# A change to a kernel

A Trainium2 kernel in raw Bass. Each change is traced through the code before it is run; then its result is given, and at the end why.

## The inputs

From the reference program:

~~~python
D_MODEL = 1024
BATCH = 1
SEQ = 512
DEPTH = 2
HEAD_DIM = 64
N_HEADS = 16
DIL_WINDOWS = (128, 512, 2048)
DIL_RATES = (1, 4, 16)
N_DIL = 3
N_KV_HEADS = 2
CMP_STRIDE = 16
CMP_LEN = 32
CMP_HIDDEN = 128
SEL_BLOCK = 64
N_SELECT = 16
SLIDE_WINDOW = 512
D_FF = 2816
Q_BLOCK = 128
ROPE_THETA = 10000.0
EPS = 1e-6
DEPTH_2 = 1
D_MIX = D_MODEL
D_LRU = D_MIX // 2
D_CONV = D_MIX - D_LRU
LRU_HEADS = 8
LRU_HEAD_DIM = D_LRU // LRU_HEADS
LRU_CONV_WIDTH = 4
LRU_C = 8.0
LRU_A_MIN = 0.9
LRU_A_MAX = 0.999
CONV_GROUPS = 8
CONV_GROUP_DIM = D_CONV // CONV_GROUPS
CONF_KERNEL = 31
PEER_HEADS = 8
PEER_N_KEYS = 128
PEER_N_EXPERTS = PEER_N_KEYS ** 2
PEER_D_QUERY = 256
PEER_HALF = PEER_D_QUERY // 2
PEER_TOPK = 16
PEER_BLOCK = 128
_drawn_inputs = setup_inputs
def setup_inputs(seed=0):
    out = dict(first_inputs(seed))
    for name, value in second_inputs(seed + 1).items():
        if name != "x":
            out[name + "_2"] = value
    return out
def setup_inputs(seed=0):
    import zlib
    import numpy as np
    out = dict(_drawn_inputs(seed))
    spreads = {}
    factors = {'a_q_gain': 6.881,
     'a_k_gain': 7.149,
     'kv_norm_g': 4.644,
     'kv_k_gain': 8.0,
     'b_q_gain': 8.0,
     'lru_b_rg_2': 36.591,
     'lru_b_ig_2': 7.661,
     'conf_norm_g_2': 13.964,
     'conf_norm_b_2': 15.289,
     'beta_lru_2': 17.473,
     'beta_conv_2': 18.682,
     'ffn_norm_g_2': 15.642,
     'final_norm_g_2': 8.694,
     'mix_norm_g_2': 2.744}
    for name, (base, spread) in spreads.items():
        noise = np.random.default_rng([zlib.crc32(name.encode()), seed]).standard_normal(out[name].shape)
        drawn = base * np.exp(spread * noise) if base else spread * noise
        out[name] = __import__('jax').numpy.asarray(drawn.astype(out[name].dtype))
    for name, factor in factors.items():
        out[name] = (out[name] * factor).astype(out[name].dtype)
    return out
~~~

## The kernel

This version passes the check below. Parts that the changes do not touch are left out, as marked.

~~~python
import concourse.bass as bass
import numpy as np
from concourse import mybir
from contextlib import ExitStack
F32 = mybir.dt.float32
F32R = mybir.dt.float32r
BF16 = mybir.dt.bfloat16
U32 = mybir.dt.uint32
ALU = mybir.AluOpType
ACT = mybir.ActivationFunctionType
AX = mybir.AxisListType
P = 128
T = 512
D = 1024
# ... lines 15 to 22 left out
NB = T // P
# ... lines 24 to 39 left out
def scratch(k, ctx, name, shape, dt=F32):
    k.made += 1
    return ctx.enter_context(k.nc.sbuf_tensor(f"{name}_{k.made}", shape, dt))
def signals(k, ctx, prefix, names):
    made = {n: ctx.enter_context(k.nc.semaphore(prefix + n)) for n in names}
    ctx.callback(lambda: [k.nc.gpsimd.sem_clear(sem) for sem in made.values()])
    return made
def two_step(eng, count, body, start=0):
    pairs = count // 2
    if pairs > 1:
        with eng.Fori(0, pairs) as i:
            body(i, start)
            body(i, start + 1)
    else:
        for c in range(start, start + 2 * pairs):
            body(0, c)
    if count % 2:
        body(0, start + count - 1)
# ... lines 58 to 63 left out
def split_hi(k, i, c):
    if isinstance(i, int) and i * 2 + c >= N_SLABS:
        return
    k.nc.scalar.wait_ge(k.raw_in[c % 2], 16 * (i + c // 2 + 1))
    k.nc.scalar.wait_ge(k.slab_used, 2 * i + c + 1)
    k.nc.scalar.activation(k.whi[:, c % 2, :], k.raw[:, c % 2, :], ACT.Copy).then_inc(k.hi_in, 1)
def split_lo(k, i, c):
    if isinstance(i, int) and i * 2 + c >= N_SLABS:
        return
    nc = k.nc
    nc.vector.wait_ge(k.hi_in, 2 * i + c + 1)
    nc.vector.tensor_tensor(k.wlo[:, c % 2, :], k.raw[:, c % 2, :], k.whi[:, c % 2, :].bitcast(F32),
                            ALU.subtract).then_inc(k.raw_free, 1)
# ... lines 77 to 79 left out
    mm = k.nc.tensor.matmul
    hi, lo = k.whi[:, slot, col:col + m], k.wlo[:, slot, col:col + m]
    mm(out, hi, rhs_hi, start=start, stop=False)
    mm(out, hi, rhs_lo, start=False, stop=False)
    return mm(out, lo, rhs_hi, start=False, stop=stop)
def mm3_moving(k, out, x_hi, x_lo, slot, col, n, start, stop):
    mm = k.nc.tensor.matmul
    hi, lo = k.whi[:, slot, col:col + n], k.wlo[:, slot, col:col + n]
    mm(out, x_hi, hi, start=start, stop=False)
    mm(out, x_hi, lo, start=False, stop=False)
    return mm(out, x_lo, hi, start=False, stop=stop)
# ... lines 91 to 93 left out
class Ada:
    def __init__(self, k, ctx, base, ring=ADA_RING):
# ... lines 96 to 116 left out
        k, ve = self.k, self.k.nc.vector
# ... lines 118 to 122 left out
        k, ve = self.k, self.k.nc.vector
        ve.wait_ge(self.s["used"], 16 * i + 8 * half + 8 + self.ring)
        at = bass.ds(16 * i + 8 * (half + self.base), KT)
# ... lines 126 to 128 left out
    def gains(self, groups):
        k, ve = self.k, self.k.nc.vector
        ve.wait_ge(self.s["read"], groups)
        for g in range(self.base, self.base + groups):
            m = k.mod[:, 8 * g:8 * g + 8]
            if g in (9, 10):
                if g == 10:
                    ins = ve.scalar_tensor_tensor(k.gain[:, 48:56], m, 1.0, col(k, "kv_g", 0, 8), ALU.add, ALU.mult)
# ... lines 137 to 140 left out
            if kind == 1:
                ins = ve.scalar_tensor_tensor(k.gain[:, at:at + 8], m, 1.0, col(k, "norm_g", at, 8), ALU.add, ALU.mult)
# ... lines 143 to 148 left out
        par_in, const, ones = signals(k, ctx, "init_", ("par_in", "const", "ones")).values()
        ada = Ada(k, ctx, 0, 2 * KT)
        ring = scratch(k, ctx, "norm_ring", [P, 2, T])
        blk = ctx.enter_context(nc.Block(no_gpsimd_drain=True))
        @blk.sync
        def _(sp):
            sp.dma_start(k.h[:], d["x"]).then_inc(const, 16)
            sp.dma_start(k.cols[:], d["cols"]).then_inc(par_in, 16)
            sp.dma_start(k.ident[:], d["ident"]).then_inc(const, 16)
            sp.wait_ge(const, 32)
            sp.sem_inc(k.n["h"], KT)
            sp.wait_ge(k.init_in[11], 16)
            load_slab(k, sp, 0, 0)
            load_slab(k, sp, 0, 1)
        @blk.gpsimd
        def _(gp):
            ada.load_c(gp, d)
            for m in range(2 * KT):
                ada.load(gp, d, 0, m)
        @blk.scalar
        def _(act):
            ada.silu_c(act)
            for t in range(KT):
                norm_square(k, act, t, t, ring)
            norm_warm(k, act)
            norm_std(k, act)
            split_hi(k, 0, 0)
        @blk.tensor
        def _(pe):
            pe.sem_inc(k.slab_used, 2)
            pe.wait_ge(ones, 1)
            for t in range(KT):
                norm_sum(k, pe, t, ring)
# ... lines 182 to 217 left out
    for _ in range(count):
        k.nc.tensor.matmul(bank(k, b), x, w, start=True, stop=True)
# ... lines 220 to 225 left out
        last = k.nc.tensor.matmul(bank(k, SUM_BANK, 1, b), total[:, b * P:(b + 1) * P], k.ones[:, 0:1],
                                  start=b == 0, stop=b == NB - 1)
# ... lines 228 to 234 left out
        last = k.nc.tensor.matmul(bank(k, SUM_BANK, 1, b), ring[:, n % 2, b * P:(b + 1) * P], k.ones[:, 0:1],
                                  start=n == 0 and b == 0, stop=n == KT - 1 and b == NB - 1)
# ... lines 237 to 247 left out
    V = k.nc.vector
# ... lines 249 to 253 left out
        last = k.nc.tensor.matmul(bank(k, rb, P, b * P), k.r4[:, 1, b:b + 1].to_broadcast([P, P]), k.ident[:],
                                  start=True, stop=True)
    last.then_inc(k.n["r"], 1)
def norm_high(k, act, stage, shift, between=None):
    for t in range(KT):
        act.wait_ge(k.n["scaled"], KT * k.heads + t + 1)
        k.nc.scalar.activation(k.xh[:, t, :], stage[:, t % 2, :], ACT.Identity,
                               bias=0.0 if shift is None else shift[:, t:t + 1]).then_inc(k.n["hi"], 1)
        if t == 2 and between:
            between()
def norm_low(k, ve, stage, gain, shift, rb, permuted=False, between=None):
    V = k.nc.vector
    ve.wait_ge(k.n["r"], k.heads + 1)
    def scaled(t):
        if t > 1:
            ve.wait_ge(k.n["lo"], KT * k.heads + t - 1)
        src, r, dst = k.h[:, t, :], bank(k, rb), stage[:, t % 2, :]
        if permuted:
            src = src.rearrange("p (m r) -> p r m", r=4)
            r = r.rearrange("p (m r) -> p r m", r=4)
            dst = dst.rearrange("p (r m) -> p r m", r=4)
# ... lines 275 to 286 left out
def mm3_tile(k, pe, t, outs, slot, cols):
    mm = k.nc.tensor.matmul
# ... lines 289 to 294 left out
        last = mm(out, k.whi[:, slot, c:c + P], k.xl[:, t, :], start=False, stop=t == KT - 1)
    return last
def mm3_tile_moving(k, pe, t, outs, slot, c, n):
    mm = k.nc.tensor.matmul
# ... lines 299 to 305 left out
        last = mm(out, k.xl[:, t, r * P:(r + 1) * P], k.whi[:, slot, c:c + n], start=False, stop=t == KT - 1)
    return last
def stage_ffn(k, name, norm, gate, d=None, ada_base=None):
# ... lines 309 to 313 left out
    with ExitStack() as ctx:
        hh = scratch(k, ctx, "hid_hi", [P, FT, T], F32R)
        hl = scratch(k, ctx, "hid_lo", [P, FT, T], F32R)
        sil = scratch(k, ctx, "silu", [P, 2, T], F32)
        ada = None
# ... lines 319 to 326 stand in the diff
                for c in range(6):
                    body(3 * i, c, i)
# ... lines 329 to 331 left out
        def _(sp):
            two_step(sp, n_in + n_out, lambda i, c: load_slab(k, sp, i, c), f + 2)
        if ada:
            @blk.gpsimd
            def _(gp):
                ada.load_c(gp, d)
# ... lines 338 to 343 stand in the diff
                act.wait_ge(k.slab_used, 2 * i + f + c + 3)
                act.wait_ge(hid_lo, 2 * i + c + 1)
                nc.scalar.activation(sil[:, c % 2, :], bank(k, c % 2), ACT.Silu).then_inc(silu_ready, 1)
                act.wait_ge(prod_ready, 2 * i + c + 3)
# ... lines 348 to 452 left out
def bank(k, b, n=T, at=0):
    return k.ps[:, b * T + at:b * T + at + n]
# ... lines 455 to 462 left out
def stage_project_dilated(k, d, hf, norm, qkT, vt, vw, mask):
    nc = k.nc
    f = FIRST["qkv"] + 18 * hf
    with ExitStack() as ctx:
        def sb(name, shape, dt=F32):
            return scratch(k, ctx, name, shape, dt)
        sq, a, b = (sb("dp_" + n, [P, T]) for n in ("sq", "a", "b"))
# ... lines 470 to 472 left out
        rinv = sb("dp_rinv", [P, 8])
# ... lines 474 to 476 left out
        blk = ctx.enter_context(nc.Block(no_gpsimd_drain=True))
# ... lines 478 to 483 left out
        def _(sp):
            sp.dma_start(rope[:], d["rope_perm"]).then_inc(s["const"], 16)
            sp.dma_start(gains[:], d["gains"][:, 0:6, :]).then_inc(s["const"], 16)
            if hf == 0:
                sp.dma_start(k.h_dram, k.h[:].rearrange("p k t -> p (k t)")).then_inc(s["kept"], 16)
                sp.dma_start(mask[:], d["mask_dil"]).then_inc(s["kept"], 16)
            two_step(sp, 18, lambda i, c: load_slab(k, sp, i, c), f + 2)
            if hf == 0:
                sp.wait_ge(s["kept"], 32)
        @blk.gpsimd
        def _(gp):
            gp.wait_ge(s["freed"], 16)
            gp.dma_start(k.v_dram.rearrange("r m n -> m r n"), vt[:, 0, :, :]).then_inc(k.v_in, 16)
            gp.wait_ge(k.v_in, 208 * hf + 16)
            for n, (first, _, _) in enumerate(WINDOWS):
                for r in range(NB):
                    gp.dma_start(vw[HD * (r % 2):HD * (r % 2) + HD, n, r // 2, :], k.v_dram[r, first:first + 64, :]).then_inc(k.v_in, 16)
            gp.wait_ge(k.v_in, 208 * hf + 208)
        @blk.tensor
        def _(pe):
            pe.sem_inc(s["tr"], 4)
# ... lines 505 to 619 left out
        def sb(name, shape, dt=F32):
            return scratch(k, ctx, name, shape, dt)
# ... lines 622 to 627 left out
        blk = ctx.enter_context(nc.Block(no_gpsimd_drain=True))
# ... lines 629 to 637 left out
        def _(sp):
            if hf == 1:
                for a, x in ((0, k.xh), (1, k.xl)):
                    sp.dma_start(x[:, 0:4, :].rearrange("p k t -> p (k t)").bitcast(F32),
                                 k.h[:, 4 * a:4 * a + 4, :].rearrange("p k t -> p (k t)")).then_inc(s["back"], 16)
                sp.wait_ge(s["back"], 32)
# ... lines 644 to 784 left out
        blk = ctx.enter_context(nc.Block(no_gpsimd_drain=True))
        o = k.h[:].rearrange("p k t -> p (k t)").rearrange("p (r n) -> p r n", r=NB)
        @blk.sync
        def _(sp):
            if attention:
                sp.wait_ge(s["tr"], KT)
            if attention or saved:
                sp.dma_start(k.h[:].rearrange("p k t -> p (k t)"), k.h_dram).then_inc(s["h_back"], 16)
            for c in range(4):
                load_slab(k, sp, 0, f + 2 + c)
# ... lines 795 to 897 left out
        def sb(name, shape, dt=F32):
            return scratch(k, ctx, name, shape, dt)
# ... lines 900 to 905 left out
        sq, t, a, b, rot = (sb("kv_" + n, [P, NB, 2, HD]) for n in ("sq", "t", "a", "b", "rot"))
        st = sb("kv_st", [P, 2, 8])
# ... lines 908 to 911 left out
        blk = ctx.enter_context(nc.Block(no_gpsimd_drain=True))
# ... lines 913 to 1070 left out
        def sb(name, shape, dt=F32):
            return scratch(k, ctx, name, shape, dt)
        sq, a, b = (sb("nq_" + n, [P, T]) for n in ("sq", "a", "b"))
# ... lines 1074 to 1083 left out
        blk = ctx.enter_context(nc.Block(no_gpsimd_drain=True))
# ... lines 1085 to 1111 left out
        def _(gp):
            nc.gpsimd.memset(kcp[:], 0.0).then_inc(s["zero"], 1)
            nc.gpsimd.memset(vcb[:], 0.0).then_inc(s["zero"], 1)
            nc.gpsimd.memset(vz[:, 0:16 * P].rearrange("p (n a d) -> p n a d", a=2, d=HD)[:, :, 0, :], 0.0).then_inc(s["zero"], 1)
            nc.gpsimd.memset(vz[:, 16 * P:16 * P + HD], 0.0).then_inc(s["zero"], 1)
            gp.wait_ge(s["trc"], 8)
            for h in range(1, 4):
                own, _ = own_rows(h)
                nc.gpsimd.tensor_copy(qs[own, h, :, :], qT[own, :, h // 2, :]).then_inc(s["qhi"], 1)
            gp.wait_ge(s["qhi"], 3)
# ... lines 1122 to 1261 left out
def stage_attend_nsa(k, d, qT, gates, rs, kk, kc, vz, vcb, qs, causal, mcmp):
    nc = k.nc
    NC, G, PAIRS = 32, 2 * NH, NH // 2
    with ExitStack() as ctx:
        def sb(name, shape, dt=F32):
            return scratch(k, ctx, name, shape, dt)
# ... lines 1268 to 1277 left out
        blk = ctx.enter_context(nc.Block(no_gpsimd_drain=True))
# ... lines 1279 to 1299 left out
        def _(gp):
            for h in range(4, NH):
                own, _, src = queries(h)
                gp.wait_ge(s["s"], item(4 * ((h - 4) // 2) + 2 + h % 2, 3) + 1)
                gp.wait_ge(s["s"], item_c((h - 4) // 2) + 1)
                nc.gpsimd.tensor_copy(qs[own, h % 4, :, :], src).then_inc(s["qhi"], 1)
# ... lines 1306 to 1581 left out
    V = k.nc.vector
# ... lines 1583 to 1591 left out
    V = k.nc.vector
    n = [0]
    def step(ins):
        n[0] += 1
        ins.then_inc(mx["lam"], 1)
        ve.wait_ge(mx["lam"], n[0])
    ve.wait_ge(mx["ex"], 2)
    e, q, q2, acc, m = (ls[:, j, :] for j in (1, 2, 3, 4, 5))
# ... lines 1600 to 1611 left out
    V = k.nc.vector
# ... lines 1613 to 1615 left out
    for n, (tap, to, at, size) in enumerate(((0, 2, 0, T - 2), (1, 1, 0, T - 1), (3, 0, 1, T - 1))):
# ... lines 1617 to 1626 left out
        blk = ctx.enter_context(nc.Block(no_gpsimd_drain=True))
        @blk.sync
        def _(sp):
            two_step(sp, 8, lambda i, c: load_slab(k, sp, i, c), f + 2)
            for dst, name in consts:
                sp.dma_start(dst[:], d[name]).then_inc(mx["const"], 16)
# ... lines 1633 to 1651 left out
            def step(i, c):
                if c > 0:
                    split_hi(k, i, f + c + 1)
                act.wait_ge(k.slab_used, 2 * i + f + c + 3)
                nc.scalar.activation(z[:, bass.ds(4 * i + 2 * c, 2), :],
                                     bank(k, 2 * (c % 2), 2 * T).rearrange("p (a t) -> p a t", a=2), ACT.Copy)\
                    .then_inc(s["read"], 1)
# ... lines 1659 to 1719 left out
def stage_branches(k, z, y, glu, acc, diag, xc, wgt, gones, rows, sel, ls, mx):
    nc = k.nc
    with ExitStack() as ctx:
# ... lines 1723 to 1735 left out
        blk = ctx.enter_context(nc.Block(no_gpsimd_drain=True))
# ... lines 1737 to 1861 left out
        def _(ve):
# ... lines 1863 to 1948 left out
            scaled(3)
# ... lines 1950 to 1970 stand in the diff
    return 2 + 3 * (j // 2) + j % 2 if j < 14 else 8 + j
def peer_order(pq, u):
# ... lines 1973 to 1975 left out
    return made + list(u[14:])
# ... lines 1977 to 1983 stand in the diff
            return lambda name, shape, dt=F32: scratch(k, stack, name, shape, dt)
        sb = into(ctx)
        sel = sb("peer_sel", [P, NB, 3, P])
        ge_flat = sb("px_act", [P, 4 * TD])
# ... lines 1988 to 1997 stand in the diff
            keys = sb("pr_keys", [P, 16, P])
            qt = sb("pr_qt", [P, 2, 2, T])
            sc, sc2 = sb("pr_s", [P, 2, 2, NB, P]), sb("pr_s2", [P, 2, NB, P])
            v, ix, ixf = sb("pr_v", [P, NB, 2, 16]), sb("pr_ix", [P, NB, 2, 16], U32), sb("pr_ixf", [P, NB, 2, 16], BF16)
            cand, cand2 = sb("pr_c", [P, NB, PAIRS]), sb("pr_c2", [P, NB, PAIRS])
            top, pos = sb("pr_top", [P, NB, 16]), sb("pr_pos", [P, NB, 16], U32)
            part_u, part_f = sb("pr_pu", [P, 4, NB, 16], U32), sb("pr_pf", [P, 4, NB, 16], BF16)
# ... lines 2005 to 2044 stand in the diff
            if between:
                between()
# ... lines 2047 to 2052 left out
        def store_act(sp, j):
            sp.wait_ge(s["ug"], 2 * j + 2 + 4)
            sp.dma_start(k.act_dram[j], ge[:, j % 2].rearrange("p c t -> p (c t)")).then_inc(s["act_out"], 16)
# ... lines 2056 to 2074 stand in the diff
                j = keys_at.get(m - 3)
# ... lines 2076 to 2089 stand in the diff
            sp.dma_start(gain[:], d["fin_g"]).then_inc(s["gain"], 16)
            for n, r in enumerate(ORDER):
                sp.wait_ge(s["o"], n + 1)
                sp.dma_start(out[r * P:(r + 1) * P, :], ot[:, n % 2, :]).then_inc(s[f"out{n % 2}"], 16)
# ... lines 2094 to 2096 left out
        def _(gp):
            asked = [0]
            def load_act(j):
                gp.wait_ge(s["act_free"], j + 1 + 2)
                if j >= 2:
                    gp.wait_ge(s["prod"], 2 * j - 2)
                gp.dma_start(ai[:, j % 2].rearrange("p c t -> p (c t)"), k.act_dram[j]).then_inc(a_in[j % 2], 16)
# ... lines 2104 to 2130 stand in the diff
                    load_act(j + 3)
                if j % 2 == 0 and j // 2 + 2 < N_U // 2:
# ... lines 2133 to 2155 left out
        def keys_of(pe, h, j, i, n, between=None):
            slab_ready(k, i, n)
            for half in range(2):
                pe.wait_ge(s["ug"], 4 * h + 2 * j + half + 1)
                for kt in range(KT):
                    last = mm3(k, bank(k, 2 * (j % 2) + half, TD), n % 2, kt * 256 + half * P, k.xh[:, kt, 0:TD],
                               k.xl[:, kt, 0:TD], kt == 0, kt == KT - 1)
# ... lines 2163 to 2176 stand in the diff
            slot = (f + AT_V + j) % 2
            for r in ((2, 0, 1) if first else range(NBD)):
                if first and r < 2:
                    pe.wait_ge(s["ug"], 2 * (N_U - 2 + r) + 2 + 4)
                tok = slice(r * P, (r + 1) * P)
                for dh in range(2):
                    for half in range(2):
                        at = half * D + dh * T
                        hi, lo = gh[:, j % 2, half, tok], gl[:, j % 2, half, tok]
# ... lines 2186 to 2191 left out
            if not final:
                last.then_inc(k.slab_used, 1)
# ... lines 2194 to 2203 stand in the diff
                keys_of(pe, 2 * i, 2 * c, 3 * i, f + 2 + 3 * c)
                scores(pe, i, c + 1)
                keys_of(pe, 2 * i, 2 * c + 1, 3 * i, f + 3 + 3 * c)
            two_step(pe, 7, head)
            for j in PLAIN:
                keys_of(pe, 0, j, 0, f + 8 + j)
                if j == PLAIN[0]:
                    pe.wait_ge(s["qc"], HEADS)
# ... lines 2212 to 2238 stand in the diff
            two_step(pe, N_U - TAIL_AT - 2, lambda i, c: keys_of(pe, i, c, i, f + 8 + c), TAIL_AT + 2)
            pe.wait_ge(s["htc"], 2 * NBD)
# ... lines 2241 to 2244 left out
        def _(act):
# ... lines 2246 to 2256 left out
            def gelu(h, j, i, n, half):
                if half == 0:
                    act.wait_ge(s["u"], 2 * h + j + 1)
                    act.wait_ge(s["act_free"], 2 * h + j + 1)
                else:
                    act.wait_ge(k.slab_used, 2 * i + n + 3)
                A(ge[:, j % 2, half, :], bank(k, 2 * (j % 2) + half, TD), ACT.Gelu_apprx_tanh).then_inc(s["ug"], 1)
# ... lines 2264 to 2283 stand in the diff
                    if half == 0 and not (isinstance(h, int) and 2 * h + j < 2):
                        act.wait_ge(k.slab_used, 2 * h + f + AT_V + j + 1)
# ... lines 2286 to 2292 stand in the diff
                split_hi(k, 3 * i, n + 1)
                query_copy(3 * i, c + 1, n)
# ... lines 2295 to 2301 left out
            for j in PLAIN:
                split_hi(k, 0, f + 8 + j + 1)
                if j == PLAIN[1]:
                    act.wait_ge(s["ht3"], 1)
# ... lines 2306 to 2349 stand in the diff
            his(0, 0)
            gelus(0, 63, 0, f + 8 + 63)
            def gelu_rows(at, n):
                act.wait_ge(s["row_used"], at + n)
                A(wts[:, at:at + n], dots[:, at:at + n], ACT.Gelu_apprx_tanh).then_inc(s["gelu"], 1)
            gelu_rows(0, P)
            def value_step(h, j):
                split_hi(k, h, f + AT_V + j + 1)
                his(h, j + 1)
# ... lines 2359 to 2366 left out
        def _(ve):
            V = nc.vector
            made = [0]
            def link(i, c, ins):
                made[0] += 1
                ins.then_inc(s["ch"], 1)
                ve.wait_ge(s["ch"], STEPS * (2 * i + c + 2) + made[0])
# ... lines 2374 to 2423 left out
            def names_and_gates(i, c):
# ... lines 2425 to 2433 left out
                for j in range(2):
                    which = part_f[:, j].rearrange("p r n -> p (r n)").unsqueeze(2).to_broadcast([P, NB * 16, 16])
# ... lines 2436 to 2439 left out
                    link(i, c, V.tensor_reduce(sel[:, :, j, bass.ds(32 * i + 16 * c, 16)], pr[:], AX.X, ALU.add))
# ... lines 2441 to 2478 stand in the diff
                V.scalar_tensor_tensor(acc, row_of(n), wts[:, bass.ds(turns * ROWS * i + n - P, 1)], acc,
                                       ALU.mult, ALU.add).then_inc(s["row_used"], 1)
            def weigh(at, n, count):
                ve.wait_ge(s["gelu"], count)
                V.tensor_tensor(wts[:, at:at + n], wts[:, at:at + n], sel[:, NBD, 2, at:at + n], ALU.mult).then_inc(s["w"], 1)
            def lows(h, j):
                for half in range(2):
                    V.wait_ge(s["hi"], 4 * h + 2 * j + half + 1)
                    V.tensor_tensor(gl[:, j % 2, half, :], pd[:, half, :], gh[:, j % 2, half, :].bitcast(F32),
# ... lines 2488 to 2494 stand in the diff
            def head(i, c):
# ... lines 2496 to 2504 left out
            split_lo(k, 0, f + 8 + PLAIN[0] + 1)
# ... lines 2506 to 2540 stand in the diff
                split_lo(k, 2 * i, f + AT_V + c + 1)
                if (c + 1) % 2 == 0:
                    V.wait_ge(g_in[((c + 1) // 2) % 2], 16 * i + 16 * ((c + 1) // 4) + 16)
# ... lines 2544 to 2556 left out
            ve.wait_ge(s["acc"], 1)
            for c in range(1, 5):
                value_step(0, c, 0, at, 0, value_ops(c))
# ... lines 2560 to 2566 stand in the diff
                at += value_ops(c)
# ... lines 2568 to 2572 left out
                    V.tensor_tensor(h_tok[:, r, :], h_tok[:, r, :], acc, ALU.add).then_inc(s["sum"], 1)
                    return
                ve.wait_ge(s["y"], r + 1)
                V.tensor_tensor(h_tok[:, r, :], h_tok[:, r, :], k.ps[:, 2 * r * T:2 * (r + 1) * T], ALU.add).then_inc(s["sum"], 1)
# ... lines 2577 to 2579 left out
                V.tensor_scalar(fin[:, 1, r:r + 1], fin[:, 0, r:r + 1], 1.0 / D, EPS, ALU.mult, ALU.add).then_inc(s["mean"], 1)
# ... lines 2581 to 2594 left out
def constants(np):
# ... lines 2596 to 2603 left out
    dist = 4 * (m[:, None, None, None] - key) + (r4[:, None] - r4[None, :])[None, :, :, None]
# ... lines 2605 to 2610 left out
    return dict(
        rope_perm=rope.reshape(P, 4, 2, HD), rope_nat=rope.reshape(NB, P, 2, HD).transpose(1, 0, 2, 3),
# ... lines 2613 to 2619 stand in the diff
    )
# ... lines 2621 to 2645 left out
def build(nc, d, out):
# ... lines 2647 to 2649 left out
    with ExitStack() as ctx:
        def sb(name, shape, dt=F32):
            return ctx.enter_context(nc.sbuf_tensor(name, shape, dt))
        k.cols = sb("cols", [P, N_COLS])
        k.mod = sb("mod", [P, COLS["b_ada"]])
        k.gain = sb("gain", [P, 56])
        k.gate = sb("gate", [P, 48])
        k.ident = sb("ident", [P, P])
# ... lines 2658 to 2681 left out
        k.kv_dram = {n: nc.dram_tensor(f"{n}_dram", shape, F32).ap() for n, shape in (
# ... lines 2683 to 2689 stand in the diff
            return k.gate[:, 24 * l + 8 * s:24 * l + 8 * s + 8]
# ... lines 2691 to 2704 left out
def layouts(np, x, c, norm_g, w_ada, b_ada, ffn_w_in, ffn_w_out, a_w_qkv, a_q_gain, a_k_gain, a_w_o, kv_norm_g,
# ... lines 2706 to 2719 left out
    def put(name, a, at=0):
# ... lines 2721 to 2739 left out
    ada = [np.asarray(w, f).T.reshape(-1, P, D)
# ... lines 2741 to 2748 left out
    a = dict(
        x=np.asarray(x, f)[0].T.reshape(KT, P, T).transpose(1, 0, 2),
        cols=np.concatenate([cols[n] for n in COLS], 1),
        ident=np.eye(P, dtype=f), c_rows=np.broadcast_to(np.asarray(c, f), (P, D)), w_ada=np.concatenate(ada, 0), slabs=slabs,
# ... lines 2753 to 2766 left out
~~~

## The check

Each version is built for the chip and then run in the instruction-level simulator with its race detector on. The run must end, and the outputs must be finite and agree with the reference within bounds. A version can fail by a data race, a semaphore race, a deadlock, NaN or inf, wrong values, a read of memory that it has not written, or a refusal by the build. The simulator fills memory that was never written with NaN and refuses most reads of bytes that still belong to an earlier tile.

## Change 1, to the kernel above

~~~diff
--- before.py
+++ after.py
@@ -319,8 +319,9 @@
         if ada_base is not None:
             ada = Ada(k, ctx, ada_base)
         total = ada.slots[0][:, 0:T] if ada else scratch(k, ctx, "norm_total", [P, T])[:]
-        silu_ready, prod_ready, hid_hi, hid_lo, y_ready = signals(
-            k, ctx, "ffn_", ("silu", "prod", "hid_hi", "hid_lo", "y")).values()
+        zero = None if ada else scratch(k, ctx, "gate_zero", [P, CLEAR])
+        silu_ready, prod_ready, hid_hi, hid_lo, y_ready, zero_set = signals(
+            k, ctx, "ffn_", ("silu", "prod", "hid_hi", "hid_lo", "y", "zero")).values()
         blk = ctx.enter_context(nc.Block(no_gpsimd_drain=True))
         def up_steps(eng, body):
             with eng.Fori(0, 3) as i:
@@ -338,6 +339,17 @@
                 with gp.Fori(0, 3) as i:
                     for m in range(2 * KT):
                         ada.load(gp, d, i, m)
+        else:
+            @blk.gpsimd
+            def _(gp):
+                nc.gpsimd.memset(zero[:], 0.0).then_inc(zero_set, 1)
+                gp.wait_ge(zero_set, 1)
+                whole = k.g_dram.rearrange("(p n) a -> p (n a)", p=P)
+                for m in range(N_CLEAR):
+                    if m >= 1:
+                        gp.wait_ge(k.zeroed, 16 * m)
+                    gp.dma_start(whole[:, m * CLEAR:(m + 1) * CLEAR], zero[:]).then_inc(k.zeroed, 16)
+                gp.wait_ge(k.zeroed, 16 * N_CLEAR)
         @blk.scalar
         def _(act):
             def up(i, c, it):
@@ -1950,21 +1962,23 @@
             low(2)
             low(3)
 HEADS, TOPK = 8, 16
-STEPS = 22
+STEPS = 23
 N_U = 64
 AT_V = 8 + N_U
 PLAIN = (14, 15, 16)
-SPREAD_AT = 17
-LAST_AT = SPREAD_AT + 40
-TAIL_AT = LAST_AT + 4
+DOTS_AT = 17
+TAIL_AT = 61
 NBD = NB - 1
 TD = NBD * P
-ROWS = 4
-OPS_SPREAD = 3
-WIDE = 6
-N_WIDE = 40 * OPS_SPREAD
-OPS_TAIL = (4, 4)
+ROWS = 8
 N_OPS = 2 * P
+N_E = P * P
+CLEAR = 1536
+N_CLEAR = P * TD // CLEAR
+SPOTS_FIRST = 5 * NBD * 16
+SPOTS_STEP = 4
+def dot_ops(j):
+    return 0 if j < DOTS_AT else 2 + (36 * (j - DOTS_AT + 1) // 46 - 36 * (j - DOTS_AT) // 46) if j < 63 else 0
 def value_ops(j):
     return 0 if j == 0 else 2 if j < 61 else 4 if j < 63 else 0
 def slab_of_keys(j):
@@ -1977,7 +1991,6 @@
 def stage_peer(k, d, norm, out):
     nc = k.nc
     f = FIRST["peer"]
-    NG = TD // 32
     PAIRS = 4 * 16 + 12 * 4
     with ExitStack() as ctx:
         def into(stack):
@@ -1988,10 +2001,12 @@
         ge = ge_flat[:].rearrange("p (j c t) -> p j c t", j=2, c=2)
         norm_ring = ge_flat[:, 0:2 * T].rearrange("p (j t) -> p j t", j=2)
         rows, x_tok = sb("ph_rows", [P, ROWS, D]), sb("ph_x", [P, D])
+        spots = sb("ph_spots", [P, NBD, P], U32)
         names, dots, wts = sb("ph_names", [P, P], U32), sb("ph_dots", [P, P]), sb("ph_w", [P, P])
         acc = bank(k, 6, D)
         h_tok = sb("px_h", [P, NB, D])
-        fin = sb("px_fin", [P, 3, P])[:, :, 0:NB]
+        fin_spot = sb("px_fin", [P, 3, P])
+        fin, spot0 = fin_spot[:, :, 0:NB], fin_spot[:, 0, 8:8 + NBD]
         iota = sb("pr_iota", [P, P])
         with ExitStack() as part:
             sb = into(part)
@@ -2005,40 +2020,26 @@
             diff, ex, den = sb("pr_diff", [P, NB, 16]), sb("pr_ex", [P, NB, 16]), sb("pr_den", [P, 2, NB])
             eq, pr = sb("pr_eq", [P, NB, 16, 16], BF16), sb("pr_pr", [P, NB, 16, 16], BF16)
             iota16 = sb("pr_iota16", [P, 16], BF16)
-        with ExitStack() as part:
-            sb = into(part)
-            g = sb("ps_g", [P, 2, P, 32])
-            st = sb("ps_t", [P, 3, TD])
-            a, b = sb("ps_a", [P, 4, 4, P]), sb("ps_b", [P, 4, 4, P])
-            minus_i, minus_g, dist = sb("ps_mi", [P, TD]), sb("ps_mg", [P, TD]), sb("ps_dist", [P, P])
+            whole = pr[:].rearrange("p r n m -> p (r n m)")[:, 0:2 * NBD * 16].bitcast(F32).rearrange("p (r n) -> p r n", r=NBD)
         with ExitStack() as part:
             sb = into(part)
             ai = sb("px_ai", [P, 2, 2, TD])
-            gt = sb("px_g", [P, 2, NG, 4, 32])
+            gt = sb("px_g", [P, 2, 4, TD])
             pd = sb("px_pd", [P, 2, TD])
             gh, gl = sb("px_gh", [P, 2, 2, TD], F32R), sb("px_gl", [P, 2, 2, TD], F32R)
-            sq, ot, gain = sb("px_sq", [P, D]), sb("px_o", [P, 2, D]), sb("px_gain", [P, D])
+            gain = sb("px_gain", [P, D])
+        ot, sq = rows[:, 0:2, :], rows[:, 2, :]
         s = signals(k, ctx, "px_", (
-            "const", "i16", "qc", "smm", "sc", "ch", "sub", "ex", "u", "ug", "chained", "tr", "st", "ab", "dist", "act_a", "mm",
-            "g", "ht", "htc", "prod", "hi", "lo", "y", "sum", "sq", "mean", "std", "rinv", "o", "out0", "out1",
-            "act_out", "act_free", "g_out", "g_free", "names", "row_used", "ht3", "htc3", "x_tok", "acc", "gelu", "w", "gain"))
+            "const", "i16", "qc", "smm", "sc", "ch", "sub", "ex", "u", "ug",
+            "ht", "htc", "prod", "hi", "lo", "y", "sum", "sq", "mean", "std", "rinv", "o", "out0", "out1",
+            "act_out", "act_free", "names", "row_used", "ht3", "htc3", "x_tok", "acc", "gelu", "w", "gain"))
         row_in = list(signals(k, ctx, "px_", [f"row{j}" for j in range(ROWS)]).values())
-        wide_in = list(signals(k, ctx, "px_", [f"wide{j}" for j in range(WIDE)]).values())
+        spread_in = list(signals(k, ctx, "px_", [f"spread{j}" for j in range(NBD)]).values())
         def row_of(n):
-            if n >= N_WIDE:
-                return rows[:, (n - N_WIDE) % ROWS, :]
-            return rows[:, n % WIDE, :] if n % WIDE < ROWS else h_tok[:, n % WIDE - ROWS, :]
-        def row_signal(n):
-            return row_in[(n - N_WIDE) % ROWS] if n >= N_WIDE else wide_in[n % WIDE]
+            return rows[:, n % ROWS, :]
         a_in = list(signals(k, ctx, "px_", [f"ain{j}" for j in range(2)]).values())
         g_in = list(signals(k, ctx, "px_", [f"gin{j}" for j in range(2)]).values())
         blk = ctx.enter_context(nc.Block(no_gpsimd_drain=True))
-        def spread_steps(eng, body, last):
-            with eng.Fori(0, 5) as i:
-                for n in range(8):
-                    body(i, n)
-            for n in range(4):
-                last(n)
         def value_steps(eng, body, between=None):
             for c in range(1, 5):
                 body(0, c)
@@ -2056,19 +2057,13 @@
         def free_act(sp, j):
             sp.wait_ge(s["act_out"], 16 * j + 16)
             sp.sem_inc(s["act_free"], 1)
-        def store_gates(sp, m):
-            sp.wait_ge(s["g"], 8 * m + 8 + 4)
-            sp.dma_start(k.g_dram[m], g[:, m % 2].rearrange("p i t -> p (i t)")).then_inc(s["g_out"], 16)
-        def free_gates(sp, m):
-            sp.wait_ge(s["g_out"], 16 * m + 16)
-            sp.sem_inc(s["g_free"], 1)
         @blk.sync
         def _(sp):
             sp.dma_start(keys[:], d["keys"]).then_inc(s["const"], 16)
             sp.dma_start(iota[:], d["iota"]).then_inc(s["const"], 16)
             sp.dma_start(x_tok[:], d["ffn_rows"]).then_inc(s["const"], 16)
+            sp.dma_start(spot0, d["spot0"]).then_inc(s["const"], 16)
             sp.sem_inc(s["act_free"], 2)
-            sp.sem_inc(s["g_free"], 2)
             keys_at = {slab_of_keys(j): j for j in range(N_U)}
             for m in range(2, AT_V + 64):
                 load_slab(k, sp, 0, f + m)
@@ -2076,14 +2071,7 @@
                 if j is not None:
                     if j > 0:
                         free_act(sp, j - 1)
-                    if SPREAD_AT < j < TAIL_AT and (j - SPREAD_AT) % 4 == 0:
-                        free_gates(sp, (j - SPREAD_AT) // 4 - 1)
                     store_act(sp, j)
-                    if j < LAST_AT and (j - SPREAD_AT) % 4 == 3 and j > SPREAD_AT:
-                        store_gates(sp, (j - SPREAD_AT) // 4)
-                    if LAST_AT <= j < TAIL_AT and (j - LAST_AT) % 2:
-                        store_gates(sp, 10 + (j - LAST_AT) // 2)
-                        free_gates(sp, 10 + (j - LAST_AT) // 2)
                 if m == 3 + slab_of_keys(N_U - 1) + 1:
                     free_act(sp, N_U - 1)
             sp.wait_ge(s["prod"], 2)
@@ -2104,27 +2092,39 @@
             def load_gates(m):
                 if m >= 2:
                     gp.wait_ge(s["prod"], 4 * m - 4)
-                gp.dma_start(gt[:, m % 2].rearrange("p g i t -> p g (i t)"),
-                             k.g_dram[:, :, 128 * m:128 * m + 128].rearrange("g p n -> p g n")).then_inc(g_in[m % 2], 16)
+                gp.dma_start(gt[:, m % 2], k.g_dram[4 * m * P * TD:4 * (m + 1) * P * TD, :]
+                             .rearrange("(i p t) a -> p i (t a)", i=4, p=P)).then_inc(g_in[m % 2], 16)
             def gather(count):
                 for n in range(asked[0], min(asked[0] + count, N_OPS)):
-                    if n >= N_WIDE + ROWS:
+                    if n >= ROWS:
                         gp.wait_ge(s["row_used"], n - ROWS + 1)
-                    elif n >= WIDE:
-                        gp.wait_ge(s["row_used"], n - WIDE + 1)
                     gp.indirect_dma_start(row_of(n), None, d["peer_u" if n < P else "peer_v"],
-                                          bass.IndirectOffsetOnAxis(names[:, n % P:n % P + 1], 0)).then_inc(row_signal(n), 16)
+                                          bass.IndirectOffsetOnAxis(names[:, n % P:n % P + 1], 0)).then_inc(row_in[n % ROWS], 16)
                     asked[0] = n + 1
+            spot_list = [(c, r, 16 * c + n) for c in range(HEADS) for r in range(NBD) for n in range(16)]
+            spotted = [0]
+            def spread(count):
+                for c, r, n in spot_list[spotted[0]:spotted[0] + count]:
+                    if n == 16 * c:
+                        if r == 0:
+                            gp.wait_ge(s["ch"], STEPS * (c + 3))
+                        if c > 0:
+                            gp.wait_ge(spread_in[r], 16 * 16 * c)
+                    gp.indirect_dma_start(k.g_dram, bass.IndirectOffsetOnAxis(spots[:, r, n:n + 1], 0),
+                                          sel[:, r, 2, n:n + 1], None, compute_op=ALU.add).then_inc(spread_in[r], 16)
+                    spotted[0] += 1
+            spread(SPOTS_FIRST)
             gp.wait_ge(s["names"], HEADS)
-            gather(WIDE)
-            for n in range(40):
-                gather(OPS_SPREAD)
-            gather(OPS_TAIL[0] - (WIDE - ROWS))
-            gp.wait_ge(s["g_free"], 12 + 2)
+            gather(ROWS)
+            for j in range(DOTS_AT, 63):
+                gather(dot_ops(j))
+                spread(SPOTS_STEP)
+            assert spotted[0] == len(spot_list)
+            for r in range(NBD):
+                gp.wait_ge(spread_in[r], 16 * P)
             for c in range(2):
                 load_gates(c)
                 load_act(c)
-            gather(OPS_TAIL[1])
             load_act(2)
             for j in range(63):
                 if j + 3 < N_U:
@@ -2163,14 +2163,6 @@
                 last.then_inc(k.slab_used if half else s["u"], 1)
                 if between:
                     between(half)
-        def gate_tokens(pe, i, q):
-            pe.wait_ge(s["ab"], 16 * i + q + 1)
-            pe.wait_ge(s["act_a"], 16 * i + q + 2)
-            pe.wait_ge(s["g"], 16 * i + q + 1)
-            for t in range(4):
-                last = nc.tensor.matmul(bank(k, 4 + q % 4, P, t * P), b[:, q % 4, t, :], a[:, q % 4, t, :],
-                                        start=True, stop=True)
-            last.then_inc(s["mm"], 1)
         def values(pe, h, j, first=False, final=False):
             pe.wait_ge(s["lo"], 4 * h + 2 * j + 2)
             slab_ready(k, h, f + AT_V + j)
@@ -2194,10 +2186,9 @@
         @blk.tensor
         def _(pe):
             pe.sem_inc(s["ug"], 4)
-            pe.sem_inc(s["mm"], 4)
             norm_start(k, pe, f)
             query(pe, 0, 0, f)
-            pe.wait_ge(s["const"], 48)
+            pe.wait_ge(s["const"], 64)
             scores(pe, 0, 0)
             def head(i, c):
                 query(pe, 3 * i, c + 1, f + 1 + 3 * c)
@@ -2212,27 +2203,11 @@
                     for q in range(KT):
                         last = nc.tensor.transpose(bank(k, 6, P, q * P), k.h[:, q, NBD * P:NB * P], k.ident[:])
                     last.then_inc(s["ht3"], 1)
-            pe.wait_ge(s["chained"], 1)
-            pe.wait_ge(s["htc3"], 1)
-            for j in range(3):
-                for r in range(NBD):
-                    last = nc.tensor.transpose(bank(k, 4 + j, P, r * P), sel[:, r, j, :], k.ident[:])
-                last.then_inc(s["tr"], 1)
-            def step(i, n):
-                keys_of(pe, 4 * i, SPREAD_AT + n, 4 * i, f + 8 + SPREAD_AT + n, lambda half: gate_tokens(pe, i, 2 * n + half))
-            def last_step(n):
-                def between(half):
-                    for q in range(2):
-                        gate_tokens(pe, 5, 4 * n + 2 * half + q)
-                keys_of(pe, 0, LAST_AT + n, 0, f + 8 + LAST_AT + n, between)
-            spread_steps(pe, step, last_step)
+            two_step(pe, TAIL_AT - DOTS_AT, lambda i, c: keys_of(pe, i, c, i, f + 8 + c), DOTS_AT)
             for half in range(2):
                 keys_of(pe, 0, TAIL_AT + half, 0, f + 8 + TAIL_AT + half)
                 for r in range(NBD):
-                    if half == 0:
-                        pe.wait_ge(s["g"], 4 * (TD // 16) + 4)
-                    else:
-                        pe.wait_ge(s["htc"], r + 1)
+                    pe.wait_ge(s["htc"] if half else s["htc3"], r + 1 if half else 1)
                     for q in range(4):
                         last = nc.tensor.transpose(bank(k, 4 + r, P, q * P), k.h[:, 4 * half + q, r * P:(r + 1) * P], k.ident[:])
                     last.then_inc(s["ht"], 1)
@@ -2264,20 +2239,6 @@
             def gelus(h, j, i, n):
                 for half in range(2):
                     gelu(h, j, i, n, half)
-            def distance(i, q):
-                act.wait_ge(s["act_a"], 16 * i + q + 1)
-                A(dist[:], iota[:], ACT.Abs, bias=minus_i[:, bass.ds(64 * i + 4 * q + 3, 1)]).then_inc(s["dist"], 1)
-            def own_token(i, q):
-                at = bass.ds(64 * i + 4 * q + 3, 1)
-                act.wait_ge(s["mm"], 16 * i + q + 1)
-                act.wait_ge(s["dist"], 16 * i + q + 1)
-                A(a[:, q % 4, 3, :], dist[:], ACT.Relu, scale=minus_g[:, at], bias=st[:, 2, at]).then_inc(s["act_a"], 1)
-            def gates_out(i, q):
-                act.wait_ge(s["mm"], 16 * i + q + 5)
-                if q % 8 == 0:
-                    act.wait_ge(s["g_free"], 2 * i + q // 8 + 1)
-                dst = g[:, q // 8, :, 4 * (q % 8):4 * (q % 8) + 4].rearrange("p i t -> p t i")
-                A(dst, bank(k, 4 + q % 4).rearrange("p (t i) -> p t i", t=4), ACT.Copy).then_inc(s["g"], 1)
             def his(h, j):
                 for half in range(2):
                     act.wait_ge(s["prod"], 4 * h + 2 * j + half + 1)
@@ -2286,7 +2247,6 @@
                     A(gh[:, j % 2, half, :], pd[:, half, :], ACT.Copy).then_inc(s["hi"], 1)
             norm_high(k, act, norm_ring, norm[1])
             query_copy(0, 0, f)
-            act.sem_inc(s["g"], 4)
             score_copy(0, 0)
             def head(i, c):
                 n = f + 1 + 3 * c
@@ -2306,44 +2266,14 @@
                     A(h_tok[:, NBD, :], bank(k, 6, D), ACT.Copy).then_inc(s["htc3"], 1)
                     exps(0, 7)
                 gelus(0, j, 0, f + 8 + j)
-            for j in range(3):
-                act.wait_ge(s["tr"], j + 1)
-                A(st[:, j, :], bank(k, 4 + j, TD), ACT.Copy).then_inc(s["st"], 1)
-            A(minus_g[:], bank(k, 6, TD), ACT.Copy, scale=-1.0).then_inc(s["st"], 1)
-            A(minus_i[:], bank(k, 4, TD), ACT.Copy, scale=-1.0).then_inc(s["st"], 1)
-            act.wait_ge(s["st"], 5)
-            act.sem_inc(s["act_a"], 1)
-            for q in range(2):
-                distance(0, q)
-                own_token(0, q)
-            def gates_of(i, q, ahead=True):
-                if ahead:
-                    distance(i, q + 2)
-                gates_out(i, q)
-                if ahead:
-                    own_token(i, q + 2)
-            def step(i, n):
-                at = 4 * i, SPREAD_AT + n, 4 * i, f + 8 + SPREAD_AT + n
-                split_hi(k, 4 * i, f + 8 + SPREAD_AT + n + 1)
-                for half in range(2):
-                    gelu(*at, half)
-                    gates_of(i, 2 * n + half)
-            def last_step(n):
-                split_hi(k, 0, f + 8 + LAST_AT + n + 1)
-                for half in range(2):
-                    gelu(0, LAST_AT + n, 0, f + 8 + LAST_AT + n, half)
-                    for q in range(4 * n + 2 * half, 4 * n + 2 * half + 2):
-                        gates_of(5, q, q < 14)
-            spread_steps(act, step, last_step)
             def tail(h, j):
                 split_hi(k, h, f + 8 + j + 1)
                 gelus(h, j, h, f + 8 + j)
+            two_step(act, TAIL_AT - DOTS_AT, tail, DOTS_AT)
             for half in range(2):
                 tail(0, TAIL_AT + half)
                 for r in range(NBD):
                     act.wait_ge(s["ht"], NBD * half + r + 1)
-                    if half == 0 and r == 0:
-                        act.wait_ge(s["row_used"], N_WIDE)
                     A(h_tok[:, r, T * half:T * half + T], bank(k, 4 + r), ACT.Copy).then_inc(s["htc"], 1)
             two_step(act, N_U - TAIL_AT - 3, tail, TAIL_AT + 2)
             split_hi(k, 0, f + AT_V)
@@ -2441,38 +2371,30 @@
                 at = bass.ds(32 * i + 16 * c, 16)
                 V.scalar_tensor_tensor(names[:, at], sel[:, NBD, 0, at], float(P), sel[:, NBD, 1, at], ALU.mult, ALU.add)\
                     .then_inc(s["names"], 1)
+                link(i, c, V.scalar_tensor_tensor(whole, sel[:, 0:NBD, 0, at], float(P), sel[:, 0:NBD, 1, at],
+                                                  ALU.mult, ALU.add))
+                V.scalar_tensor_tensor(spots[:, :, at], whole, float(TD), spot0.unsqueeze(2).to_broadcast([P, NBD, 16]),
+                                       ALU.mult, ALU.add)
                 ve.wait_ge(s["ex"], 2 * i + c + 1)
                 link(i, c, V.tensor_reduce(den[:, 0, :], ex[:], AX.X, ALU.add))
                 link(i, c, V.reciprocal(den[:, 1, :], den[:, 0, :]))
                 link(i, c, V.tensor_tensor(sel[:, :, 2, bass.ds(32 * i + 16 * c, 16)], ex[:],
                                            den[:, 1, :].unsqueeze(2).to_broadcast([P, NB, 16]), ALU.mult))
                 assert made[0] == STEPS
-            def one_hots(i, q, at_i):
-                if at_i is not None:
-                    ve.wait_ge(s["mm"], at_i)
-                for t in range(3):
-                    at = bass.ds(64 * i + 4 * q + t, 1)
-                    V.tensor_scalar(a[:, q % 4, t, :], iota[:], st[:, 0, at], st[:, 2, at], ALU.is_equal, ALU.mult)
-                which = st[:, 1, bass.ds(64 * i + 4 * q, 4)].unsqueeze(2).to_broadcast([P, 4, P])
-                V.tensor_tensor(b[:, q % 4, :, :], which, iota[:].unsqueeze(1).to_broadcast([P, 4, P]),
-                                ALU.is_equal).then_inc(s["ab"], 1)
             def products(h, j):
                 V.wait_ge(a_in[j % 2], 16 * h + 16 * (j // 2) + 16)
                 for half in range(2):
                     if half == 0 and not (isinstance(h, int) and 2 * h + j < 1):
                         V.wait_ge(s["lo"], 4 * h + 2 * j)
-                    gv = gt[:, (j // 2) % 2, :, 2 * (j % 2) + half, :]
-                    V.tensor_tensor(pd[:, half, :].rearrange("p (g t) -> p g t", g=NG),
-                                    ai[:, j % 2, half, :].rearrange("p (g t) -> p g t", g=NG), gv, ALU.mult)\
-                        .then_inc(s["prod"], 1)
+                    V.tensor_tensor(pd[:, half, :], ai[:, j % 2, half, :], gt[:, (j // 2) % 2, 2 * (j % 2) + half, :],
+                                    ALU.mult).then_inc(s["prod"], 1)
             def row_ready(turns, i, n):
-                past = (n - N_WIDE) // ROWS if n >= N_WIDE else n // WIDE
-                ve.wait_ge(row_signal(n), 16 * (turns * i + past + 1))
+                ve.wait_ge(row_in[n % ROWS], 16 * (turns * i + n // ROWS + 1))
             def dot(turns, i, n):
                 row_ready(turns, i, n)
                 row = row_of(n)
                 V.scalar_tensor_tensor(row, row, 1.0, x_tok[:], ALU.mult, ALU.mult,
-                                       accum_out=dots[:, bass.ds(turns * WIDE * i + n, 1)]).then_inc(s["row_used"], 1)
+                                       accum_out=dots[:, bass.ds(turns * ROWS * i + n, 1)]).then_inc(s["row_used"], 1)
             def add_row(turns, i, n):
                 row_ready(turns, i, n)
                 ve.wait_ge(s["row_used"], turns * ROWS * i + n)
@@ -2488,7 +2410,7 @@
                                     ALU.subtract).then_inc(s["lo"], 1)
             ve.sem_inc(s["ch"], 2 * STEPS)
             norm_low(k, ve, norm_ring, norm[0], norm[1], 5)
-            ve.wait_ge(s["const"], 48)
+            ve.wait_ge(s["const"], 64)
             V.tensor_copy(iota16[:], iota[:, 0:16]).then_inc(s["i16"], 1)
             ve.wait_ge(s["i16"], 1)
             best_of_each(0, 0)
@@ -2506,35 +2428,19 @@
             best_of_pairs(0, 7)
             split_lo(k, 0, f + 8 + PLAIN[1] + 1)
             names_and_gates(0, 7)
-            ve.sem_inc(s["chained"], 1)
             split_lo(k, 0, f + 8 + PLAIN[2] + 1)
             ve.wait_ge(s["htc3"], 1)
             V.scalar_tensor_tensor(x_tok[:], h_tok[:, NBD, :], k.r4[:, 1, NBD:NB], x_tok[:], ALU.mult, ALU.mult)\
                 .then_inc(s["x_tok"], 1)
-            ve.wait_ge(s["st"], 3)
-            for q in range(4):
-                one_hots(0, q, None)
             ve.wait_ge(s["x_tok"], 1)
-            def step(i, n):
-                split_lo(k, 4 * i, f + 8 + SPREAD_AT + n + 1)
-                for q in range(2):
-                    one_hots(i, 2 * n + 4 + q, 16 * i + 2 * n + q + 5)
-                for m in range(OPS_SPREAD):
-                    dot(8 * OPS_SPREAD // WIDE, i, OPS_SPREAD * n + m)
-            def last_step(n):
-                split_lo(k, 0, f + 8 + LAST_AT + n + 1)
-                if n < 3:
-                    for q in range(4):
-                        one_hots(5, 4 * n + 4 + q, 80 + 4 * n + q + 5)
-            spread_steps(ve, step, last_step)
-            at = 40 * OPS_SPREAD
-            for n in range(3):
-                split_lo(k, 0, f + 8 + TAIL_AT + n + 1)
-                if n == 2:
+            at = 0
+            for j in range(DOTS_AT, N_U):
+                split_lo(k, 0, f + 8 + j + 1)
+                if j == 63:
                     V.wait_ge(g_in[0], 16)
                     products(0, 0)
                     lows(0, 0)
-                for m in range(OPS_TAIL[n] if n < 2 else 0):
+                for m in range(dot_ops(j)):
                     dot(0, 0, at)
                     at += 1
             def value_step(i, c, turns, at, of, ops):
@@ -2560,7 +2466,7 @@
                 at += value_ops(c)
             with ve.Fori(0, 14) as i:
                 for c in range(1, 5):
-                    value_step(i + 1, c, 2, at + 2 * (c - 1), i, value_ops(c))
+                    value_step(i + 1, c, 1, at + 2 * (c - 1), i, value_ops(c))
             at += 14 * 8
             for c in range(61, 63):
                 value_step(0, c, 0, at, 0, value_ops(c))
@@ -2613,7 +2519,7 @@
         mask_dil=np.concatenate([band, np.broadcast_to(np.concatenate([rate4, rate16], 1)[:, None], (P, NB, 256))], 2),
         mask_causal=np.concatenate([np.zeros((P, 384)), rate4], 1),
         mask_cmp=np.where((ends[None, None, :] <= t[:, :, None]) & (np.arange(32) < 31), 0.0, NEG),
-        iota=np.broadcast_to(np.arange(P, dtype=f), (P, P)),
+        iota=np.broadcast_to(np.arange(P, dtype=f), (P, P)), spot0=np.arange(TD, dtype=f).reshape(NBD, P).T,
         group_ones=np.kron(np.eye(2), np.ones((HD, HD))),
         group_sel=np.kron(np.eye(2), np.ones((HD, 1))),
         group_rows=np.kron(np.eye(8), np.ones((1, HD))).reshape(8, 4, P),
@@ -2683,7 +2589,8 @@
             ("kT", [HD, 2, 2, T]), ("vn", [P, 2, NB, P]), ("kcT", [HD, 2, 31]), ("vc", [31, 2, HD]))}
         k.v_dram = nc.dram_tensor("v_dram", [NB, P, T], F32).ap()
         k.act_dram = nc.dram_tensor("act_dram", [64, P, 2 * TD], F32).ap()
-        k.g_dram = nc.dram_tensor("gate_dram", [TD // 32, P, P * 32], F32).ap()
+        k.g_dram = nc.dram_tensor("gate_dram", [N_E * TD, 1], F32).ap()
+        k.zeroed = ctx.enter_context(nc.semaphore("zeroed"))
         def ga(l, s):
             return k.gain[:, 24 * l + 8 * s:24 * l + 8 * s + 8], k.mod[:, shift_of(l, s):shift_of(l, s) + 8]
         def gt(l, s):
~~~

### Trace

1. Hunks in order.
- `stage_ffn`: new scratch `zero` [P,1536], semaphore `zero_set`, and a gpsimd body clearing `k.g_dram` in 32 pieces, counted on `k.zeroed`.
- Constants: `STEPS` 23, `ROWS` 8, `dot_ops`, `CLEAR`, `SPOTS_*`; the spread phase goes.
- `stage_peer` buffers: `rows` doubled, `spots` added, `spot0` inside `px_fin`, `whole` over `pr`, the `ps_` part removed, `gt` reshaped, `ot`/`sq` moved into `rows`; semaphores `spread_in`, `row_in` x8.
- sync: `spot0` load, gate stores gone. gpsimd: scatter-adds `spread`, new `load_gates`, new gather schedule.
- PE and ACT: gate matmuls, one-hot work and copies gone; plain `two_step` over 44 key slabs; transposes wait `htc3`.
- DVE: `whole`, `spots`, `products`, `row_ready`, dots j=17..62, value loop turns 1.
- `constants` gains `spot0`; `g_dram` becomes [N_E*TD,1].

2. Clearing. N_CLEAR = 128*384/1536 = 32, and `whole` there is 16384*384/128 = 49152 = 32*1536 columns, so the cover is exact. `memset ... .then_inc(zero_set, 1)` is waited by `gp.wait_ge(zero_set, 1)`. Piece m waits 16*m; the last wait is 512, inside the block. Would a second call without `ada` meet an already full `k.zeroed`? The call lines are not printed; DEPTH is 2 and both kinds of call exist in the code, which fits a single call without `ada`. The semaphore is kept across stages, so `signals` does not clear it midway. `zero` takes 6144 bytes on the branch that has no Ada ring.

3. Space in `stage_peer`, in bytes. Old parts: ps 32768+4608+16384+3072+512 = 57344 and px 50176. The pr part is 8192*3+4096+512+512+256+3584+512+1536+544+2048+2048+32 = 40256. New px is 6144+12288+3072+12288+4096 = 37888. The largest part drops from 57344 to 40256, saving 17088. Growth is rows 16384 and spots 1536, 17920 together: net +832. Does that overflow? The printed peer scratch is 6144+6144+32768+4096+1536+1536+16384+1536+512+40256 = 110912; h, xh, xl and three double slabs of 2048 columns add 98304, giving 209216 of about 212,800. Small columns (`cols`, `mod`, ident and so on) share about 3,600 bytes, and `N_COLS` is left out. No overflow is shown, but the margin is thin.

4. Part overlap. px now shares bytes with pr directly. `load_gates`/`load_act` run after `gp.wait_ge(spread_in[r], 16 * P)`, whose last DMAs were issued after `ch >= STEPS * (c + 3)` with c=7, the end of the last DVE chain. That chain consumes the last scores and exps, so PE and ACT use of pr has ended. `pd`, `gh`, `gl` start at j=63, after `g_in[0]`. `gain` follows `prod` 2. All are ordered.

5. DVE chain. One `link` is added, so 22 becomes 23 and the assert matches. `whole` (first 96 bf16 of `pr`, 48 fp32, shape 3x16) is written after `tensor_reduce(... pr ...)` was linked, and `spots` reads it after its own link. `spots` carries no increment: can gpsimd read it early? Three linked DVE operations follow it in the same queue; the last is the `sel[...,2,...]` write bringing `ch` to 23*(c+3). ScalarE/VectorE queues are strict FIFO, as the Trainium skill's PSUM page states, and each later link waits completion with `spots` ahead of it. Head 0: 46+23 = 69 = 23*3. Head 7: 230 = 23*10. Closed.

6. `spot0` [p,r] = r*128+p is loaded into columns 8:11 of `px_fin`, away from `fin` 0:4; DVE and PE wait 64 = four loads. Largest spot: 16383*384+383 = 6291455, below 2^24, so fp32 is exact and in bounds.

7. Scatter-add. Could two accumulates meet on one element? In one DMA the tokens differ over partitions. Over n within one head and r, the top-16 experts differ. Over r tokens differ. Over heads the same expert can recur; `gp.wait_ge(spread_in[r], 16 * 16 * c)` waits for all 16*c earlier DMAs of that r. The Trainium skill's DMA page warns that an overlapping accumulate can lose additions and wants the earlier semaphore; the full count of everything issued provides it. A wait for the total issued is not filled early by another DMA. Accumulate is on gpsimd, as required, with fp32 both sides. Would the detector treat each indirect destination as the whole tensor? Its model is not printed; the real elements are disjoint.

8. Counts. SPOTS_FIRST 240, then 4*46 capped at 384: the assert holds. `dot_ops` sums 92+36 = 128 over j=17..62. Gathers: 8+128 = 136; n=135 waits `row_used` 128, reached at j=62, before DVE waits `g_in[0]` at j=63. Gpsimd then loads gates. No cycle appears, since nothing earlier in the key loop waits on that load.

9. Row slots. Dot n waits `16*(n//8+1)` on `row_in[n%8]`; gather n+8 waits `row_used` n+1. Values start at 128; c=1..4 reach 136. In the loop, trip i uses 136+8i..143+8i: with turns 1, 16*(i+17+1) is right for each static slot; the last trip ends at 248, and j=61,62 add 4 each to 256. `wts` offset 8i+n-128 agrees.

10. Gate layout. Address (key0*128+key1)*384+t; `load_gates` m reads key0 = 4m..4m+3 with `p` = key1. `products` j, half uses 2*(j%2)+half of gt slot (j//2)%2: key0 = 2j+half. It matches the old partition (second key) and chunk. m=31 ends at 128*128*384, the end of the tensor.

11. PE/ACT. `two_step` with 44 gives 22 trips over slabs 17..60, then 61, 62 and 63 as before. Does removing the `g` wait expose banks 4..6? Half 0 waits `htc3`, an ACT increment after the bank 6 copy and, in queue order, after its score copies. Half 1 waits `htc` per bank. The removed `row_used` wait covered rows kept in `h_tok`, which no longer holds any.

12. `ot`/`sq` in `rows`: their writers follow `sum`, which DVE issues after the last `add_row`; by then all 256 gathers have been waited for. Final output slots 0 and 1 keep their `out0`/`out1` semaphores.

13. No fault follows. The riskiest access is the concurrent scatter-add into `k.g_dram`, closed by `gp.wait_ge(spread_in[r], 16 * 16 * c)` and the final 2048 waits; the thin SBUF margin and the detector's view of indirect writes remain. The forecast is a pass.

Verdict before the run: it passes the check (chance of passing: 75 in 100).

### Result

The version passed the check. It also gave the right result on a Trainium2 chip.

## Why change 1 passed

A near version failed with a semaphore race:

~~~text
SemaphoreRace: Pool (I-15730) waits for semaphore $136 zeroed >= 16, which can be met by Pool (I-15727) (incremented it to 16) and also by Pool (I-15728) (incremented it to 32): on hardware the wait may pass after either.
~~~

From that version to this one:

~~~diff
--- before.py
+++ after.py
@@ -347,7 +347,8 @@
                 whole = k.g_dram.rearrange("(p n) a -> p (n a)", p=P)
                 for m in range(N_CLEAR):
-                    if m >= 2:
-                        gp.wait_ge(k.zeroed, 16 * (m - 1))
+                    if m >= 1:
+                        gp.wait_ge(k.zeroed, 16 * m)
                     gp.dma_start(whole[:, m * CLEAR:(m + 1) * CLEAR], zero[:]).then_inc(k.zeroed, 16)
+                gp.wait_ge(k.zeroed, 16 * N_CLEAR)
         @blk.scalar
         def _(act):
@@ -2113,5 +2114,4 @@
                                           sel[:, r, 2, n:n + 1], None, compute_op=ALU.add).then_inc(spread_in[r], 16)
                     spotted[0] += 1
-            gp.wait_ge(k.zeroed, 16 * N_CLEAR)
             spread(SPOTS_FIRST)
             gp.wait_ge(s["names"], HEADS)
~~~

The easiest place to break was the new clearing loop, where every DMA increments the one semaphore `k.zeroed`. Here `if m >= 1:` and `gp.wait_ge(k.zeroed, 16 * m)` make piece m wait for the total of all m pieces already issued, so at most one is in flight. Piece 1 waits 16, piece 31 waits 496, and `gp.wait_ge(k.zeroed, 16 * N_CLEAR)` waits 512.

The near version waited `16 * (m - 1)` from m = 2. Pieces 0 and 1 were then both in flight at a wait for 16. The message says that I-15730's `zeroed >= 16` can be met by I-15727 or by I-15728; these are likely pieces 0 and 1.

The rule comes from the message, and the Trainium skill's page "DMA: Bandwidth & Descriptors" agrees: a DMA's increments arrive engine by engine, so with a shared semaphore a later DMA can fill an earlier one's count. In the near version the pieces are disjoint, all write zeros, and a wait for 512 stood before `spread(SPOTS_FIRST)`; an early pass between pieces would likely corrupt nothing by itself (chip not run). Its printed lines, though, show no wait for the last pieces inside the block that owns the scratch `zero`, so a later stage could reuse those bytes while a piece still reads them; the wait for 512 that the repair moves into the block closes that too.

The scatter-adds keep the same rule: `gp.wait_ge(spread_in[r], 16 * 16 * c)` waits for everything issued so far for that r.

The trace in hindsight. Step 2 recorded the deciding facts, that piece m waits 16*m and the last wait is 512, but never asked whether two DMAs in flight could meet one wait. Step 7 applied that test, to `spread_in` only, and step 13 named the scatter-add as the riskiest access. Recounted sums hold: +832 bytes, 230 = 23*10, 128 dots, 256 gathers. The result settles the SBUF margin of step 3 and the detector's view of indirect writes in step 7; a pass does not count the calls without `ada` of step 2, though it shows no fault from them. Step 3 left `N_COLS` open, step 2 guessed the calls, and step 11 rested partly on left-out score and query lines.

To carry over. When a loop of DMAs shares one completion semaphore, check that each wait counts every increment issued so far, except one that is ordered after the increments it counts. A wait that lags by one piece can be met by either of two DMAs in flight when nothing orders the second's increment after the first's.
